# A change to a kernel

A Trainium2 kernel in Tile. Each change is traced through the code before it is run; then its result is given, and at the end why.

## The inputs

From the reference program:

~~~python
D_MODEL = 1024
BATCH = 1
SEQ = 512
DEPTH = 2
HEAD_DIM = 64
ROPE_THETA = 10000.0
NORM_EPS = 1e-6
D_FF = 4 * D_MODEL
Q_BLOCK = 128
A_HEADS = D_MODEL // (2 * HEAD_DIM)
IDX_HEADS = 4
DSA_TOPK = 256
B_HEADS = D_MODEL // (2 * HEAD_DIM)
B_KV_GROUPS = 2
CMP_BLOCK = 32
CMP_STRIDE = 16
CMP_HIDDEN = 256
SLC_BLOCK = 64
SLC_TOPN = 16
WINDOW = 512
C_HEADS = D_MODEL // (2 * HEAD_DIM)
EVEN_SPLITS = (A_HEADS * HEAD_DIM, HEAD_DIM, HEAD_DIM, IDX_HEADS * HEAD_DIM, HEAD_DIM, IDX_HEADS, B_HEADS * HEAD_DIM, 6 * B_KV_GROUPS * HEAD_DIM, 3 * B_HEADS)
EVEN_IN = sum(EVEN_SPLITS)
EVEN_MIX = (A_HEADS + B_HEADS) * HEAD_DIM
ODD_MIX = C_HEADS * 2 * HEAD_DIM
ODD_IN = 3 * ODD_MIX
kernel_name = 'hybrid_dsa_nsa_diffattn_trunk'
_drawn_inputs = setup_inputs
def setup_inputs(seed: int = 0) -> dict:
    key = jax.random.key(seed)
    ks = jax.random.split(key, 16)
    ne = (DEPTH + 1) // 2
    no = DEPTH // 2
    def nrm(k, shape, fan_in):
        return jax.random.normal(k, shape, jnp.float32) * (fan_in ** -0.5)
    def gain(k, shape):
        return 1.0 + 0.05 * jax.random.normal(k, shape, jnp.float32)
    return {
        'x': jax.random.normal(ks[0], (BATCH, SEQ, D_MODEL), jnp.float32),
        'mix_norm_g': gain(ks[1], (DEPTH, D_MODEL)),
        'mlp_norm_g': gain(ks[2], (DEPTH, D_MODEL)),
        'even_w_in': nrm(ks[3], (ne, D_MODEL, EVEN_IN), D_MODEL),
        'even_cmp_pe': 0.02 * jax.random.normal(ks[4], (ne, 2, CMP_BLOCK, HEAD_DIM), jnp.float32),
        'even_cmp_w1': nrm(ks[5], (ne, 2, CMP_BLOCK * HEAD_DIM, CMP_HIDDEN), CMP_BLOCK * HEAD_DIM),
        'even_cmp_w2': nrm(ks[6], (ne, 2, CMP_HIDDEN, HEAD_DIM), CMP_HIDDEN),
        'even_w_out': nrm(ks[7], (ne, EVEN_MIX, D_MODEL), EVEN_MIX),
        'odd_w_in': nrm(ks[8], (no, D_MODEL, ODD_IN), D_MODEL),
        'odd_lambda': 0.1 * jax.random.normal(ks[9], (no, 4, HEAD_DIM), jnp.float32),
        'odd_subln_g': gain(ks[10], (no, 2 * HEAD_DIM)),
        'odd_w_out': nrm(ks[11], (no, ODD_MIX, D_MODEL), ODD_MIX),
        'mlp_w_up': nrm(ks[12], (DEPTH, D_MODEL, D_FF), D_MODEL),
        'mlp_w_down': nrm(ks[13], (DEPTH, D_FF, D_MODEL), D_FF),
        'final_norm_g': gain(ks[14], (D_MODEL,)),
    }
def setup_inputs(seed=0):
    import zlib
    import numpy as np
    out = dict(_drawn_inputs(seed))
    spreads = {}
    factors = {'even_cmp_pe': 8.0, 'odd_lambda': 8.0}
    for name, (base, spread) in spreads.items():
        noise = np.random.default_rng([zlib.crc32(name.encode()), seed]).standard_normal(out[name].shape)
        drawn = base * np.exp(spread * noise) if base else spread * noise
        out[name] = jnp.asarray(drawn.astype(out[name].dtype))
    for name, factor in factors.items():
        out[name] = (out[name] * factor).astype(out[name].dtype)
    return out
~~~

## The kernel

This version passes the check below. Parts that the changes do not touch are left out, as marked.

~~~python
import math
from contextlib import ExitStack
import concourse.bass as bass
import concourse.tile as tile
from concourse import mybir
from concourse._compat import with_exitstack
from concourse.masks import make_identity
F32 = mybir.dt.float32
F32R = mybir.dt.float32r
BF = mybir.dt.bfloat16
AF = mybir.ActivationFunctionType
OP = mybir.AluOpType
AX = mybir.AxisListType
T, D, FF = 512, 1024, 4096
NT, ND = 4, 8
EPS = 1e-6
BIG = 1.0e30
LAMBDA_INIT = 0.8 - 0.6 * math.exp(-0.3)
# ... lines 19 to 74 stand in the diff
        split(wh, wl, raw, eng)
        return wh, wl
    def mm3(o, ah, al, bh, bl, start, stop):
        nc.tensor.matmul(o, ah, bh, start=start, stop=False)
        nc.tensor.matmul(o, ah, bl, start=False, stop=False)
        nc.tensor.matmul(o, al, bh, start=False, stop=stop)
    def rstd_of(src):
        ss = small.tile([128, NT, 2], F32, name="ss")
        for c in range(2):
            for t in range(NT):
                junk = small.tile([128, 512], BF, name="junk", bufs=1)
                nc.scalar.activation(junk, src[:, t, c * 512:(c + 1) * 512], AF.Square,
                                     accum_out=ss[:, t, c:c + 1])
        v = small.tile([128, NT], F32, name="v")
        nc.vector.tensor_tensor(v, ss[:, :, 0], ss[:, :, 1], op=OP.add)
        nc.vector.tensor_scalar(v, v, 1.0 / D, EPS, op0=OP.mult, op1=OP.add)
        ln = small.tile([128, NT], F32, name="ln")
        nc.scalar.activation(ln, v, AF.Ln)
        r0 = small.tile([128, NT], F32, name="r0")
# ... lines 94 to 97 left out
        nc.vector.tensor_scalar(q, q, -0.5, 1.5, op0=OP.mult, op1=OP.add)
        r = small.tile([128, NT], F32, name="r")
        nc.vector.tensor_tensor(r, r0, q, op=OP.mult)
        return r
    def xtiles():
        return [xpool.tile([128, 2, T], F32R, name="x4", tag="x4") for _ in range(8)]
    def xsl(xt, lo, c, sl=slice(None)):
        return xt[2 * (c // 2) + lo][:, c % 2, sl]
    def trans_in(g0):
        xt = xtiles()
        for c in range(ND):
            ps = bank()
            for t in range(NT):
                nc.tensor.transpose(ps[:, t * 128:(t + 1) * 128], h[:, t, c * 128:(c + 1) * 128], ident)
            g = gcol[:, g0 + c:g0 + c + 1]
            xh, xl = xsl(xt, 0, c), xsl(xt, 1, c)
            nc.scalar.activation(xh, ps, AF.Copy, scale=g)
# ... lines 115 to 121 stand in the diff
                kk = 2 * kb + k
                for t in range(NT):
                    s = slice(t * 128, (t + 1) * 128)
                    mm3(o[t][:, :n], xsl(xt, 0, k0 + kk, s), xsl(xt, 1, k0 + kk, s), wh[:, k], wl[:, k],
                        kk == 0, kk == nk - 1)
        return o
    def out_proj(xt, k0, nk, W, eng=None):
        for c in range(2):
            o = gemm_tok(xt, k0, nk, W, c * 512, 512, eng)
# ... lines 131 to 138 stand in the diff
        with tc.tile_pool(name=f"mlp{layer}", bufs=2) as mp:
            for half in range(2):
# ... lines 141 to 147 stand in the diff
                            kk = 2 * kb + k
                            for f in range(4):
                                s = slice(f * 128, (f + 1) * 128)
                                mm3(o[f], wh[:, k, s], wl[:, k, s], xsl(xt, 0, kk), xsl(xt, 1, kk),
                                    kk == 0, kk == ND - 1)
                    uh = mp.tile([128, 4, T], F32R, name="uh", bufs=4)
                    ul = mp.tile([128, 4, T], F32R, name="ul", bufs=4)
                    for f in range(4):
                        ru = mp.tile([128, T], F32, name="ru")
                        nc.scalar.activation(ru, o[f], AF.Relu)
                        v = mp.tile([128, T], F32, name="vu")
                        nc.vector.tensor_tensor(v, o[f], ru, op=OP.mult)
# ... lines 160 to 166 stand in the diff
                            kk = 2 * kb + k
                            uh, ul = us[kk // 4]
                            for t in range(NT):
                                s = slice(t * 128, (t + 1) * 128)
                                mm3(o[t], uh[:, kk % 4, s], ul[:, kk % 4, s], wh[:, k], wl[:, k],
                                    kk == 0, kk == 15)
                    for t in range(NT):
                        hs = h[:, t, c * 512:(c + 1) * 512]
                        nc.vector.scalar_tensor_tensor(hs, o[t], r2[:, t:t + 1], hs, op0=OP.mult, op1=OP.add)
    def tables(r):
        tq = small.tile([128, 2, NT, 2, 32], F32, name="tq", bufs=1)
        tk = small.tile([128, 2, NT, 2, 32], F32, name="tk", bufs=1)
        for t in range(NT):
            rt = r[:, t:t + 1]
            nc.vector.tensor_scalar(tk[:, 0, t], cs[:, 0, t, None, :].to_broadcast([128, 2, 32]), rt, None,
                                    op0=OP.mult)
            nc.vector.tensor_scalar(tk[:, 1, t, 0], cs[:, 1, t], rt, -1.0, op0=OP.mult, op1=OP.mult)
            nc.vector.tensor_scalar(tk[:, 1, t, 1], cs[:, 1, t], rt, None, op0=OP.mult)
        nc.vector.tensor_scalar(tq, tk, -0.125, None, op0=OP.mult)
        return tq, tk
# ... lines 187 to 194 stand in the diff
        for s in range(2):
            nc.vector.tensor_tensor(t2[:, :, s * 32:(s + 1) * 32], v[:, :, 1 - s],
# ... lines 197 to 229 stand in the diff
        tq, tk = tables(r)
# ... lines 231 to 291 stand in the diff
                nc.gpsimd.memset(xc[c][64:, :, T - 16:].bitcast(F32), 0.0)
            o = gemm_tok(xt, 0, ND, w_in0, 1476, 512, nc.gpsimd)
            for t in range(NT):
                ro = rope(tp, o[t], 8, tk, t)
                put_k(tp, ro[:, 4:6], ks, t)
                for g in range(2):
                    put_v(o[t][:, 384 + g * 64:448 + g * 64], t, vb[g], 0)
                for c in range(2):
                    xab = t2([128, 2, 2, 64], name="xab")
                    pc = pet[:, c][:, None].to_broadcast([128, 2, 2, 64])
                    if c == 0:
                        nc.vector.tensor_tensor(xab, ro[:, 0:2, None, :].to_broadcast([128, 2, 2, 64]), pc, op=OP.add)
                    else:
                        for a in range(2):
                            nc.vector.scalar_tensor_tensor(
                                xab[:, :, a], o[t][:, 128:256].rearrange("p (g d) -> p g d", g=2), r[:, t:t + 1],
                                pet[:, c, a][:, None, :].to_broadcast([128, 2, 64]), op0=OP.mult, op1=OP.add)
                    cst = t2([128, 2, 2, 128], F32R, name="cst")
                    split(cst[:, 0].rearrange("p g e -> p (g e)"), cst[:, 1].rearrange("p g e -> p (g e)"),
                          xab.rearrange("p g a d -> p (g a d)"))
                    ps = bank(F32R)
                    for i in range(4):
                        nc.tensor.transpose(ps[:, tsl(i)], cst[:, i // 2, i % 2], ident_r)
                    pv = ps.rearrange("p (i q) -> p i q", i=4).bitcast(F32)
                    nc.scalar.copy(xc[c][:64, :, tsl(t)], pv[:64])
                    if t == 0:
                        nc.scalar.copy(xc[c][64:, :, 0:112], pv[64:, :, 16:])
                    else:
                        nc.scalar.copy(xc[c][64:, :, t * 128 - 16:t * 128 + 112], pv[64:])
            o = gemm_tok(xt, 0, ND, w_in0, 1988, 280, nc.gpsimd)
            for t in range(NT):
                ro = rope(tp, o[t], 2, tk, t)
                put_k(tp, ro, kw, t)
                for g in range(2):
                    put_v(o[t][:, 128 + g * 64:192 + g * 64], t, vb[g], 1)
                sg = small.tile([128, 24], F32, name="sg")
                nc.vector.tensor_scalar(sg, o[t][:, 256:280], r[:, t:t + 1], None, op0=OP.mult)
                nc.scalar.activation(sg, sg, AF.Exp, scale=-1.0)
                nc.vector.tensor_scalar(sg, sg, 1.0, None, op0=OP.add)
                nc.vector.reciprocal(gate[:, t].rearrange("p g j b -> p (g j b)"), sg)
            qb = [q4(), q4()]
            o = gemm_tok(xt, 0, ND, w_in0, 964, 512, nc.gpsimd)
# ... lines 334 to 345 stand in the diff
                    wl = wpool.tile([128, 4, 256], F32R, name="wl", tag="wl")
                    split(wh, wl, raw, nc.gpsimd)
                    for k in range(4):
                        l = lb * 4 + k
                        xv = xc[c].rearrange("p (a g) t -> p a (g t)", a=2)
                        sl = slice(l, 2 * T, 16)
                        mm3(ps[:64, :256], xv[:, 0, sl], xv[:, 1, sl], wh[:, k], wl[:, k], l == 0, l == 15)
                y = ps[:64, :256]
                u = t2([128, 256], name="gu")
                nc.scalar.activation(u[:64], y, AF.Square)
                nc.vector.tensor_scalar(u[:64], u[:64], 0.044715, 1.0, op0=OP.mult, op1=OP.add)
                nc.vector.tensor_tensor(u[:64], u[:64], y, op=OP.mult)
                e = t2([128, 256], name="ge")
                nc.scalar.activation(e[:64], u[:64], AF.Exp, scale=-GELU_C)
# ... lines 360 to 375 stand in the diff
                else:
# ... lines 377 to 397 stand in the diff
                sm = small.tile([128, 4], F32, name="sm", bufs=6)
                P = []
                for b in range(4 // hb):
                    s = bank()
# ... lines 402 to 411 stand in the diff
                                             accum_out=sm[:, j:j + 1])
                        P.append(e[:, i])
                rs = small.tile([128, 4], F32, name="rs", bufs=6)
                nc.vector.tensor_scalar(rs, sm, 1e-30, None, op0=OP.max)
                nc.vector.reciprocal(rs, rs)
                if gt is not None:
                    nc.vector.tensor_tensor(rs, rs, gt, op=OP.mult)
# ... lines 419 to 441 stand in the diff
                e = t2([128, 4, 32], name="ec")
                nc.vector.tensor_tensor(e, sv, nm[:, :, None].to_broadcast([128, 4, 32]), op=OP.subtract)
                nc.scalar.activation(e, e, AF.Exp, scale=-1.0)
                rs = small.tile([128, 4], F32, name="rs", bufs=6)
                nc.vector.tensor_reduce(rs, e, axis=AX.X, op=OP.add)
                nc.vector.tensor_scalar(rs, rs, 1e-30, None, op0=OP.max)
                nc.vector.reciprocal(rs, rs)
                nc.vector.tensor_tensor(rs, rs, gate[:, qt, g, :, 0], op=OP.mult)
                nc.vector.tensor_tensor(e, e, rs[:, :, None].to_broadcast([128, 4, 32]), op=OP.mult)
                pst = t2([128, 4, 3, 32], F32R, name="pst")
# ... lines 452 to 471 stand in the diff
                n = (t + 1) * 128
                sc = score[t]
                for _ in range(16):
                    m8 = small.tile([128, 8], F32, name="m8")
                    nc.vector.max(m8, sc)
                    nc.vector.match_replace(sc, m8, sc, -3.4e38)
                bias[t] = ep.tile([128, n], BF, name=f"bias{t}")
                nc.vector.tensor_scalar(bias[t], sc, -3.2e38, BIG, op0=OP.is_gt, op1=OP.mult)
            qa = [q4(), q4()]
            o = gemm_tok(xt, 0, ND, w_in0, 0, 512, nc.gpsimd)
# ... lines 482 to 505 stand in the diff
            nc.gpsimd.dma_start(lamb, lam[None].to_broadcast([128, 4, 64]))
            lt = op.tile([128, 2, 64], F32, name="lt")
            nc.vector.tensor_tensor(lt, lamb[:, 0::2], lamb[:, 1::2], op=OP.mult)
            ls = op.tile([128, 2], F32, name="ls")
            nc.vector.tensor_reduce(ls, lt, axis=AX.X, op=OP.add)
            nc.scalar.activation(ls, ls, AF.Exp)
            nlam = op.tile([128, 1], F32, name="nlam")
            nc.vector.tensor_tensor(nlam, ls[:, 1:2], ls[:, 0:1], op=OP.subtract)
            nc.vector.tensor_scalar(nlam, nlam, -LAMBDA_INIT, None, op0=OP.add)
# ... lines 515 to 517 left out
            ones = op.tile([128, 128], F32, name="ones")
            nc.vector.memset(ones, 1.0)
# ... lines 520 to 537 stand in the diff
                    nc.scalar.activation(vh[:, t], o[t], AF.Copy, scale=r[:, t:t + 1])
                    nc.vector.scalar_tensor_tensor(vl[:, t], o[t], r[:, t:t + 1], vh[:, t].bitcast(F32), op0=OP.mult,
                                                   op1=OP.subtract)
                return q, k, vh, vl
            def head(j, q, k, vh, vl, oh, ol):
                A = []
                for qt in range(NT):
                    n = (qt + 1) * 128
                    hb = 2 if qt < 2 else 1
                    nm = small.tile([128, 2], F32, name="nm", bufs=6)
                    sm = small.tile([128, 2], F32, name="sm", bufs=6)
                    es = []
                    for b in range(2 // hb):
                        s = bank()
# ... lines 552 to 562 stand in the diff
                                                 scale=-1.0, accum_out=sm[:, c:c + 1])
                            es.append(e[:, i])
                    rs = small.tile([128, 2], F32, name="rs", bufs=6)
                    nc.vector.tensor_scalar(rs, sm, 1e-30, None, op0=OP.max)
                    nc.vector.reciprocal(rs, rs)
                    nc.vector.tensor_tensor(rs[:, 1:2], rs[:, 1:2], nlam, op=OP.mult)
# ... lines 569 to 586 stand in the diff
                nc.tensor.matmul(pss, ones_r, sh, start=True, stop=False)
# ... lines 588 to 594 stand in the diff
            ot = xtiles()
            for j in range(4):
                head(j, *p, xsl(ot, 0, j), xsl(ot, 1, j))
            p = project(1)
            for j in range(4):
                head(j, *p, xsl(ot, 0, 4 + j), xsl(ot, 1, 4 + j))
            out_proj(ot, 0, 4, w_out1, nc.gpsimd)
            out_proj(ot, 4, 4, w_out1, nc.gpsimd)
    if upto >= 1 and upto != 50:
        even()
    if upto >= 2:
        mlp(0)
    if upto >= 3 and upto != 50:
# ... lines 608 to 614 stand in the diff
        nc.vector.scalar_tensor_tensor(h[:, t], h[:, t], r[:, t:t + 1], gb, op0=OP.mult, op1=OP.mult)
        nc.sync.dma_start(out[0, t * 128:(t + 1) * 128], h[:, t])
# ... lines 617 to 620 left out
_OUTS = [((1, 512, 1024), 'float32')]
def _shape_constants():
# ... lines 623 to 634 stand in the diff
    from concourse.bass_utils import run_bass_kernel_spmd as _run
    nc = _bacc.Bacc("TRN2", target_bir_lowering=False, num_devices=1)
    arrays, args = {}, []
    def put(name, a):
        a = _np.ascontiguousarray(a)
        arrays[f"in_{name}_dram"] = a
        args.append(nc.dram_tensor(f"in_{name}_dram", a.shape, mybir.dt.from_np(a.dtype), kind="ExternalInput").ap())
# ... lines 642 to 646 left out
    for i, (shape, dtype) in enumerate(_OUTS):
        dt = mybir.dt.from_np(_np.dtype(dtype))
        args.append(nc.dram_tensor(f"out_{i}_dram", shape, dt, kind="ExternalOutput").ap())
# ... lines 650 to 653 left out
~~~

## The check

Each version is built for the chip and then run in the instruction-level simulator with its race detector on. The run must end, and the outputs must be finite and agree with the reference within bounds. A version can fail by a data race, a semaphore race, a deadlock, NaN or inf, wrong values, a read of memory that it has not written, or a refusal by the build. The simulator fills memory that was never written with NaN and refuses most reads of bytes that still belong to an earlier tile. Tile gives a tile its slot at its first write; tiles of one tag take their slots in the order in which the code first writes them, while other ready work may be reordered; a deadlock over slots is found when the kernel is built.

## Change 1, to the kernel above

~~~diff
--- before.py
+++ after.py
@@ -19,56 +19,48 @@
 GELU_C = 2.0 * math.sqrt(2.0 / math.pi)
 @with_exitstack
 def trunk_kernel(ctx, tc, x, mix_g, mlp_g, w_in0, pe, cw1, cw2, w_out0, w_in1, lam, sub_g, w_out1,
-                 w_up, w_down, fin_g, cos_d, sin_d, causal_d, cmpmask_d, out, upto=99):
+                 w_up, w_down, fin_g, const_d, out, upto=99):
     nc = tc.nc
     consts = ctx.enter_context(tc.tile_pool(name="consts", bufs=1))
     small = ctx.enter_context(tc.tile_pool(name="small", bufs=4))
-    xpool = ctx.enter_context(tc.tile_pool(name="xpool", bufs=10))
+    xpool = ctx.enter_context(tc.tile_pool(name="xpool", bufs=12))
     wpool = ctx.enter_context(tc.tile_pool(name="wpool", bufs=2))
-    psum = ctx.enter_context(tc.tile_pool(name="psum", bufs=8, space=bass.MemoryType.PSUM))
-    nc.scalar.preload_act_table_set("natural_log_exp_and_others")
-    def bank(dt=F32):
-        return psum.tile([128, 512], dt, name="ps", tag="ps")
+    psum = ctx.enter_context(tc.tile_pool(name="psum", bufs=1, space=bass.MemoryType.PSUM))
+    def bank(dt=F32, tag="s"):
+        return psum.tile([128, 512], dt, name="ps" + tag, tag=tag, bufs={"g": 4, "s": 2, "pt": 1, "o": 1}[tag])
+    cst = consts.tile([128, 1024], F32, name="cst")
+    nc.scalar.dma_start(cst, const_d)
+    ident, causal_f = cst[:, 0:128], cst[:, 128:256]
+    cmpm_f = cst[:, 256:384]
+    cs = cst[:, 384:640].rearrange("p (a t j) -> p a t j", a=2, t=NT)
+    sel = cst[:32, 640:896].rearrange("p (a q) -> p a q", a=2)
+    gv = consts.tile([32, 128], F32, name="gv")
+    nc.scalar.dma_start(gv[0:16], mix_g.rearrange("l (c p) -> (l c) p", p=128))
+    nc.scalar.dma_start(gv[16:32], mlp_g.rearrange("l (c p) -> (l c) p", p=128))
     h = consts.tile([128, NT, D], F32, name="h")
     xr = x[0].rearrange("(t p) d -> p t d", p=128)
     for c in range(4):
         nc.sync.dma_start(h[:, :, c * 256:(c + 1) * 256], xr[:, :, c * 256:(c + 1) * 256])
-    gv = consts.tile([32, 128], F32, name="gv")
-    for i in range(2):
-        nc.gpsimd.dma_start(gv[16 * i:16 * i + 8], mix_g[i].rearrange("(c p) -> c p", p=128))
-        nc.gpsimd.dma_start(gv[16 * i + 8:16 * i + 16], mlp_g[i].rearrange("(c p) -> c p", p=128))
-    cs = consts.tile([128, 2, NT, 32], F32, name="cs")
-    nc.gpsimd.dma_start(cs[:, 0], cos_d.rearrange("(t p) j -> p t j", p=128))
-    nc.gpsimd.dma_start(cs[:, 1], sin_d.rearrange("(t p) j -> p t j", p=128))
-    ident = consts.tile([128, 128], F32, name="ident")
-    make_identity(nc, ident)
+    nc.scalar.preload_act_table_set("natural_log_exp_and_others")
     ident_r = consts.tile([128, 128], F32R, name="ident_r")
     nc.vector.tensor_copy(ident_r, ident)
     ident_b = consts.tile([128, 128], BF, name="ident_b")
     nc.vector.tensor_copy(ident_b, ident)
     eps = consts.tile([128, 1], F32, name="eps")
     nc.vector.memset(eps, EPS)
-    gps = bank()
+    causal_b = consts.tile([128, 128], BF, name="causal_b")
+    nc.vector.tensor_scalar(causal_b, causal_f, BIG, None, op0=OP.mult)
+    cmpm_b = consts.tile([128, NT, 32], BF, name="cmpm_b")
+    nc.vector.tensor_scalar(cmpm_b.rearrange("p t n -> p (t n)"), cmpm_f, BIG, None, op0=OP.mult)
+    gps = bank(tag="o")
     nc.tensor.transpose(gps[:, :32], gv, ident[:32, :32])
     gcol = consts.tile([128, 32], F32, name="gcol")
     nc.vector.tensor_copy(gcol, gps[:, :32])
-    causal_f = consts.tile([128, 128], F32, name="causal_f")
-    nc.gpsimd.dma_start(causal_f, causal_d)
-    causal_b = consts.tile([128, 128], BF, name="causal_b")
-    nc.vector.tensor_scalar(causal_b, causal_f, BIG, None, op0=OP.mult)
-    caus01 = consts.tile([128, 128], F32, name="caus01")
-    nc.vector.tensor_scalar(caus01, causal_f, -1.0, 1.0, op0=OP.mult, op1=OP.add)
-    causfill = consts.tile([128, 128], F32, name="causfill")
-    nc.vector.tensor_scalar(causfill, causal_f, -3.0e38, None, op0=OP.mult)
-    cmpm_f = consts.tile([128, NT, 32], F32, name="cmpm_f")
-    nc.gpsimd.dma_start(cmpm_f, cmpmask_d.rearrange("(t p) n -> p t n", p=128))
-    cmpm_b = consts.tile([128, NT, 32], BF, name="cmpm_b")
-    nc.vector.tensor_scalar(cmpm_b, cmpm_f, BIG, None, op0=OP.mult)
     def split(dst_h, dst_l, src, eng=None):
         nc.scalar.copy(dst_h, src)
         (eng or nc.vector).tensor_tensor(dst_l, src, dst_h.bitcast(F32), op=OP.subtract)
     def wblock(W, k0, c0, n, eng=None, kc=2):
-        raw = wpool.tile([128, kc, n], F32, name="wraw", tag="wraw", bufs=3)
+        raw = wpool.tile([128, kc, n], F32, name="wraw", tag="wraw", bufs=2)
         nc.sync.dma_start(raw, W[k0 * 128:(k0 + kc) * 128, c0:c0 + n].rearrange("(k p) n -> p k n", p=128))
         wh = wpool.tile([128, kc, n], F32R, name="wh", tag="wh")
         wl = wpool.tile([128, kc, n], F32R, name="wl", tag="wl")
@@ -115,7 +107,7 @@
             nc.vector.scalar_tensor_tensor(xl, ps, g, xh.bitcast(F32), op0=OP.mult, op1=OP.subtract)
         return xt
     def gemm_tok(xt, k0, nk, W, c0, n, eng=None):
-        o = [bank() for _ in range(NT)]
+        o = [bank(tag="g") for _ in range(NT)]
         for kb in range(nk // 2):
             wh, wl = wblock(W, k0 + 2 * kb, c0, n, eng)
             for k in range(2):
@@ -131,8 +123,12 @@
             for t in range(NT):
                 hs = h[:, t, c * 512:(c + 1) * 512]
                 nc.vector.tensor_tensor(hs, o[t], hs, op=OP.add)
+    alt = [0]
+    def banks4():
+        alt[0] ^= 1
+        return [bank(tag=g) for g in (("g", "g", "g", "g") if alt[0] else ("s", "s", "pt", "o"))]
     def mlp(layer):
-        xt = trans_in(16 * layer + 8)
+        xt = trans_in(16 + 8 * layer)
         r = rstd_of(h)
         r2 = small.tile([128, NT], F32, name="r2")
         nc.vector.tensor_tensor(r2, r, r, op=OP.mult)
@@ -141,7 +137,7 @@
                 us = []
                 for fg in range(4):
                     c0 = (half * 4 + fg) * 512
-                    o = [bank() for _ in range(4)]
+                    o = banks4()
                     for kb in range(ND // 2):
                         wh, wl = wblock(w_up[layer], 2 * kb, c0, 512)
                         for k in range(2):
@@ -160,7 +156,7 @@
                         split(uh[:, f], ul[:, f], v)
                     us.append((uh, ul))
                 for c in range(2):
-                    o = [bank() for _ in range(NT)]
+                    o = banks4()
                     for kb in range(8):
                         wh, wl = wblock(w_down[layer], half * 16 + 2 * kb, c * 512, 512)
                         for k in range(2):
@@ -187,8 +183,8 @@
     def rope(pool, ps, nh, tab, t):
         n = nh * 64
         v = ps[:, :n].rearrange("p (a s j) -> p a s j", s=2, j=32)
-        t1 = pool.tile([128, nh, 64], F32, name="t1", tag="t2")
-        t2 = pool.tile([128, nh, 64], F32, name="t2", tag="t2")
+        t1 = pool.tile([128, nh, 64], F32, name="t1", tag="r")
+        t2 = pool.tile([128, nh, 64], F32, name="t2", tag="r")
         nc.vector.tensor_tensor(t1, ps[:, :n].rearrange("p (a e) -> p a e", e=64),
                                 tab[:, 0, t].rearrange("p s j -> p (s j)")[:, None, :].to_broadcast([128, nh, 64]),
                                 op=OP.mult)
@@ -197,33 +193,44 @@
                                     tab[:, 1, t, s][:, None, :].to_broadcast([128, nh, 32]), op=OP.mult)
         nc.vector.tensor_tensor(t1, t1, t2, op=OP.add)
         return t1
-    def stage(pool, o, nh):
-        st = pool.tile([128, nh, 2, 64], F32R, name="st", tag="t2")
-        split(st[:, :, 0], st[:, :, 1], o)
-        return st
     def tsl(t):
         return slice(t * 128, (t + 1) * 128)
-    def put_q(pool, o, dst, t):
-        st = stage(pool, o, 4)
+    def reserve(tl):
+        return tl, nc.gpsimd.memset(tl[:, 0, 0:1].bitcast(F32), 0.0)
+    def after(res, ins):
+        tc.add_manual_dep(ins.ins, res.ins.name,
+                          mybir.DependencyInfo(mybir.DependencyClass.NoSync, mybir.DependencyReason.DATA),
+                          reason="the destination is free")
+    def put_q(pool, o, dst, t, kind, res=None):
+        st = pool.tile([128, 4, 2, 64], F32R, name="st", tag="r")
+        if kind == 2:
+            sv = st.rearrange("p (a b) s d -> p a (b s) d", b=2)
+            ov = o.rearrange("p (a b) d -> p a b d", b=2)
+            split(sv[:, :, 0:4:3], sv[:, :, 1:3], ov)
+        else:
+            split(st[:, :, kind], st[:, :, 1 - kind], o)
         ps = bank(F32R)
         for j in range(4):
-            nc.tensor.transpose(ps[:, tsl(j)], st[:, j].rearrange("p a d -> p (a d)"), ident_r)
+            i = nc.tensor.transpose(ps[:, tsl(j)], st[:, j].rearrange("p a d -> p (a d)"), ident_r)
+            if res is not None and j == 0:
+                after(res, i)
         nc.scalar.copy(dst[:, :, tsl(t)], ps.rearrange("p (j q) -> p j q", j=4).bitcast(F32))
-    def put_k(pool, o, dst, t):
-        st = pool.tile([128, 2, 2, 2, 64], F32R, name="st", tag="t2")
-        ob = o[:, :, None, :].to_broadcast([128, 2, 2, 64])
-        for a in range(2):
-            nc.scalar.copy(st[:, a, 0], ob[:, a])
-            nc.vector.tensor_tensor(st[:, a, 1], ob[:, a], st[:, a, 0].bitcast(F32), op=OP.subtract)
+    def put_k(pool, o, dst, t, res=None):
+        st = pool.tile([128, 3, 2, 64], F32R, name="st", tag="r")
+        nc.scalar.copy(st[:, 0:2], o[:, :, None, :].to_broadcast([128, 2, 2, 64]))
+        nc.vector.tensor_tensor(st[:, 2], o, st[:, 0:2, 0].bitcast(F32), op=OP.subtract)
         ps = bank(F32R)
-        for j in range(4):
-            nc.tensor.transpose(ps[:, tsl(j)], st[:, j // 2, j % 2].rearrange("p a d -> p (a d)"), ident_r)
-        nc.scalar.copy(dst[:, :, tsl(t)], ps.rearrange("p (j q) -> p j q", j=4).bitcast(F32))
-    def qk(o, q, kh, kl, mo=None, mask=None):
-        nc.tensor.matmul(o, q, kh, start=True, stop=False)
+        for j in range(3):
+            i = nc.tensor.transpose(ps[:, tsl(j)], st[:, j].rearrange("p a d -> p (a d)"), ident_r)
+            if res is not None and j == 0:
+                after(res, i)
+        nc.scalar.copy(dst[:, :, tsl(t)], ps[:, :384].rearrange("p (j q) -> p j q", j=3).bitcast(F32))
+    def qk(o, q, k, i, ks, mo=None, mask=None):
+        half = slice(64 * i, 64 * i + 64)
+        nc.tensor.matmul(o, q, k[:, i, ks], start=True, stop=False)
         if mo is not None:
             nc.tensor.matmul(mo, ident_b, mask, start=False, stop=False)
-        nc.tensor.matmul(o, q, kl, start=False, stop=True)
+        nc.tensor.matmul(o, q[half], k[half, 2, ks], start=False, stop=True)
     def even():
         xt = trans_in(0)
         r = rstd_of(h)
@@ -231,61 +238,63 @@
         with ExitStack() as es:
             ep = es.enter_context(tc.tile_pool(name="ep", bufs=1))
             q4p = es.enter_context(tc.tile_pool(name="q4p", bufs=4))
-            tp = es.enter_context(tc.tile_pool(name="tp", bufs=13))
-            def t2(shape, dt=F32, name="tt"):
-                return tp.tile(shape, dt, name=name, tag="t2")
+            tp = es.enter_context(tc.tile_pool(name="tp", bufs=4))
+            def t2(shape, dt=F32, name="tt", tag="t2"):
+                return tp.tile(shape, dt, name=name, tag=tag, bufs={"t2": 3, "e": 6, "p": 4}[tag])
             def q4(dt=F32R):
                 return q4p.tile([128, 4, T], dt, name="q4", tag="q4")
-            kai = ep.tile([128, 4, T], F32R, name="kai")
-            ks = ep.tile([128, 4, T], F32R, name="ks")
-            kw = ep.tile([128, 4, T], F32R, name="kw")
-            va = ep.tile([128, 17, 64], F32R, name="va")
-            vb = [ep.tile([128, 33, 64], F32R, name=f"vb{g}") for g in range(2)]
-            for vt in (va, vb[0], vb[1]):
-                nc.gpsimd.memset(vt[:, 0::2].bitcast(F32), 0.0)
+            kai = ep.tile([128, 3, T], F32R, name="kai")
+            ks = ep.tile([128, 3, T], F32R, name="ks")
+            kw = ep.tile([128, 3, T], F32R, name="kw")
+            va = ep.tile([128, 8, 64], F32R, name="va")
+            vb = [ep.tile([128, 16, 64], F32R, name=f"vb{g}") for g in range(2)]
             wi = ep.tile([128, NT, 4], F32, name="wi")
             gate = ep.tile([128, NT, 2, 4, 3], F32, name="gate")
+            pe_s = ep.tile([32, 2, 64], F32, name="pe_s")
+            nc.scalar.dma_start(pe_s, pe.rearrange("c l d -> l c d"))
             pet = ep.tile([128, 2, 2, 64], F32, name="pet")
+            pps = bank(tag="o")
             for c in range(2):
                 for a in range(2):
-                    for p in range(8):
-                        nc.gpsimd.dma_start(pet[p * 16:(p + 1) * 16, c, a], pe[c, a * 16:(a + 1) * 16])
-            w2 = ep.tile([128, 2, 2, 2, 64], F32, name="w2")
-            for c in range(2):
-                for a in range(2):
-                    nc.gpsimd.dma_start(w2[:, c, :, a], cw2[c].rearrange("(k p) d -> p k d", p=128))
+                    nc.tensor.matmul(pps[:, (2 * c + a) * 64:(2 * c + a + 1) * 64], sel[:, a], pe_s[:, c], start=True,
+                                     stop=True)
+            nc.vector.tensor_copy(pet.rearrange("p c a d -> p (c a d)"), pps[:, :256])
+            w2 = ep.tile([128, 4, 64], F32, name="w2")
+            nc.scalar.dma_start(w2, cw2.rearrange("c (k p) d -> p (c k) d", p=128))
             kcd = ep.tile([128, 2, 2, 32], F32R, name="kcd")
-            vcd = ep.tile([96, 2, 3, 64], F32R, name="vcd")
-            nc.gpsimd.memset(vcd.bitcast(F32), 0.0)
+            vcd = ep.tile([96, 2, 64], F32R, name="vcd")
             def put_v(ps, t, vt, v):
-                b = 1 + (v * NT + t) * 4
+                b = (v * NT + t) * 2
                 rt = r[:, t:t + 1]
                 nc.scalar.activation(vt[:, b], ps, AF.Copy, scale=rt)
-                nc.vector.scalar_tensor_tensor(vt[:, b + 2], ps, rt, vt[:, b].bitcast(F32), op0=OP.mult,
+                nc.vector.scalar_tensor_tensor(vt[:, b + 1], ps, rt, vt[:, b].bitcast(F32), op0=OP.mult,
                                                op1=OP.subtract)
             qi = q4()
-            o = gemm_tok(xt, 0, ND, w_in0, 512, 452, nc.gpsimd)
+            o = gemm_tok(xt, 0, ND, w_in0, 512, 452)
             for t in range(NT):
                 ro = rope(tp, o[t], 7, tk, t)
-                put_q(tp, ro[:, 2:6], qi, t)
+                put_q(tp, ro[:, 2:6], qi, t, 1)
                 put_k(tp, ro[:, 0:7:6], kai, t)
                 put_v(o[t][:, 64:128], t, va, 0)
                 nc.vector.tensor_scalar(wi[:, t], o[t][:, 448:452], r[:, t:t + 1], None, op0=OP.mult)
             score = {}
             for t in range(1, NT):
                 n = (t + 1) * 128
-                sc = t2([128, n], name="sc")
+                sc = ep.tile([128, n], F32, name=f"sc{t}")
                 for j in range(4):
                     ps = bank()
-                    qk(ps[:, :n], qi[:, j, tsl(t)], kai[:, 2, :n], kai[:, 3, :n])
+                    qk(ps[:, :n], qi[:, j, tsl(t)], kai, 1, slice(0, n))
                     rel = t2([128, n], name="rel")
                     nc.scalar.activation(rel, ps[:, :n], AF.Relu)
                     if j == 0:
                         nc.vector.tensor_scalar(sc, rel, wi[:, t, 0:1], None, op0=OP.mult)
                     else:
                         nc.vector.scalar_tensor_tensor(sc, rel, wi[:, t, j:j + 1], sc, op0=OP.mult, op1=OP.add)
-                nc.vector.tensor_tensor(sc[:, t * 128:], sc[:, t * 128:], caus01, op=OP.mult)
-                nc.vector.tensor_tensor(sc[:, t * 128:], sc[:, t * 128:], causfill, op=OP.add)
+                cz = small.tile([128, 128], F32, name="cz", bufs=1)
+                nc.vector.tensor_scalar(cz, causal_f, -1.0, 1.0, op0=OP.mult, op1=OP.add)
+                nc.vector.tensor_tensor(sc[:, t * 128:], sc[:, t * 128:], cz, op=OP.mult)
+                nc.vector.scalar_tensor_tensor(sc[:, t * 128:], causal_f, -3.0e38, sc[:, t * 128:], op0=OP.mult,
+                                               op1=OP.add)
                 score[t] = sc
             xc = [q4(), q4()]
             for c in range(2):
@@ -334,12 +343,12 @@
             for t in range(NT):
                 ro = rope(tp, o[t], 8, tq, t)
                 for g in range(2):
-                    put_q(tp, ro[:, 4 * g:4 * g + 4], qb[g], t)
+                    put_q(tp, ro[:, 4 * g:4 * g + 4], qb[g], t, g)
             for c in range(2):
                 ps = bank()
                 wv = cw1[c].rearrange("(a l d) f -> a d l f", a=2, d=64)
                 for lb in range(4):
-                    raw = wpool.tile([128, 4, 256], F32, name="wraw", tag="wraw", bufs=3)
+                    raw = wpool.tile([128, 4, 256], F32, name="wraw", tag="wraw", bufs=2)
                     for a in range(2):
                         nc.sync.dma_start(raw[64 * a:64 * a + 64], wv[a, :, 4 * lb:4 * lb + 4])
                     wh = wpool.tile([128, 4, 256], F32R, name="wh", tag="wh")
@@ -360,16 +369,17 @@
                 nc.vector.tensor_scalar(e[:64], e[:64], 1.0, None, op0=OP.add)
                 nc.vector.reciprocal(e[:64], e[:64])
                 nc.vector.tensor_tensor(e[:64], e[:64], y, op=OP.mult)
-                ps2 = bank()
+                ps2 = bank(tag="o")
                 for k in range(2):
                     nc.tensor.transpose(ps2[:, k * 64:k * 64 + 64], e[:64, tsl(k)], ident[:64, :64])
                 yT = t2([128, 2, 64], name="yT")
                 nc.scalar.copy(yT.rearrange("p k n -> p (k n)"), ps2[:, :128])
-                ps3 = bank()
+                ps3 = bank(tag="o")
                 if c == 0:
-                    for k in range(2):
-                        nc.tensor.matmul(ps3[:, :64], w2[:, c, k].rearrange("p a d -> p (a d)"), yT[:, k],
-                                         start=k == 0, stop=k == 1)
+                    for a in range(2):
+                        for k in range(2):
+                            nc.tensor.matmul(ps3[64 * a:64 * a + 64, :64], w2[:, 2 * c + k], yT[:, k],
+                                             start=k == 0, stop=k == 1)
                     pk = ps3[:, :64].rearrange("p (g n) -> p g n", g=2)
                     nc.scalar.copy(kcd[:, 0], pk)
                     nc.vector.tensor_tensor(kcd[:, 1], pk, kcd[:, 0].bitcast(F32), op=OP.subtract)
@@ -377,21 +387,22 @@
                     for g in range(2):
                         pg = ps3[:32, 64 * g:64 * g + 64]
                         for k in range(2):
-                            nc.tensor.matmul(pg, yT[:, k, 32 * g:32 * g + 32], w2[:, c, k, 0], start=k == 0,
+                            nc.tensor.matmul(pg, yT[:, k, 32 * g:32 * g + 32], w2[:, 2 * c + k], start=k == 0,
                                              stop=k == 1)
                     for g in range(2):
                         pg = ps3[:32, 64 * g:64 * g + 64]
-                        nc.scalar.copy(vcd[:32, g, 1], pg)
-                        nc.scalar.copy(vcd[64:, g, 1], pg)
-                        nc.vector.tensor_tensor(vcd[32:64, g, 1], pg, vcd[:32, g, 1].bitcast(F32), op=OP.subtract)
+                        nc.scalar.copy(vcd[:32, g], pg)
+                        nc.scalar.copy(vcd[64:, g], pg)
+                        nc.vector.tensor_tensor(vcd[32:64, g], pg, vcd[:32, g].bitcast(F32), op=OP.subtract)
             ot = xtiles()
-            SLOT = (0, 2, 1, 3)
             def finish(po, c0, qt):
-                v = po[:, :256].rearrange("p (c q) -> p c q", c=2)
-                oh = ot[c0][:, :, tsl(qt)]
-                nc.scalar.copy(oh, v)
-                nc.vector.tensor_tensor(ot[c0 + 1][:, :, tsl(qt)], v, oh.bitcast(F32), op=OP.subtract)
-            def attend(po, first, last, qs, k, kcol, vt, v, qt, bias, gt):
+                v = po[:64].rearrange("p (c b q) -> p c b q", c=2, b=2)
+                for b in range(2):
+                    half = slice(64 * b, 64 * b + 64)
+                    oh = ot[c0][half, :, tsl(qt)]
+                    nc.scalar.copy(oh, v[:, :, b])
+                    nc.vector.tensor_tensor(ot[c0 + 1][half, :, tsl(qt)], v[:, :, b], oh.bitcast(F32), op=OP.subtract)
+            def attend(po, first, last, qs, k, ki, vt, v, qt, bias, gt):
                 n = (qt + 1) * 128
                 hb = (4, 2, 1, 1)[qt]
                 nm = small.tile([128, 4], F32, name="nm", bufs=6)
@@ -402,10 +413,10 @@
                     for i in range(hb):
                         si = s[:, i * n:(i + 1) * n]
                         mo, mask = (si[:, qt * 128:], causal_b) if bias is None else (si, bias)
-                        qk(si, qs[:, b * hb + i, tsl(qt)], k[:, kcol, :n], k[:, kcol + 1, :n], mo, mask)
+                        qk(si, qs[:, b * hb + i, tsl(qt)], k, ki, slice(0, n), mo, mask)
                     nc.vector.tensor_reduce(nm[:, b * hb:(b + 1) * hb], s[:, :hb * n].rearrange("p (i n) -> p i n", i=hb),
                                             axis=AX.X, op=OP.min)
-                    e = t2([128, hb, n], name="e")
+                    e = t2([128, hb, n], name="e", tag="e")
                     for i in range(hb):
                         j = b * hb + i
                         nc.scalar.activation(e[:, i], s[:, i * n:(i + 1) * n], AF.Exp, bias=nm[:, j:j + 1], scale=-1.0,
@@ -419,23 +430,20 @@
                 for j in range(4):
                     nc.vector.tensor_scalar(P[j], P[j], rs[:, j:j + 1], None, op0=OP.mult)
                 for kb in range(qt + 1):
-                    ps = bank()
+                    ps = bank(tag="pt")
                     for i in range(4):
-                        nc.tensor.transpose(ps[:, tsl(i)], P[SLOT[i]][:, tsl(kb)], ident)
-                    ph, pl = t2([128, 512], F32R, name="ph"), t2([128, 512], F32R, name="pl")
+                        nc.tensor.transpose(ps[:, tsl(i)], P[i][:, tsl(kb)], ident)
+                    ph, pl = t2([128, 512], F32R, name="ph", tag="p"), t2([128, 512], F32R, name="pl", tag="p")
                     split(ph, pl, ps)
-                    b = 1 + (v * NT + kb) * 4
-                    for par in range(2):
-                        vh, vl = [vt[:, z - par:z - par + 2].rearrange("p a d -> p (a d)") for z in (b, b + 2)]
-                        c = slice(par * 256, par * 256 + 256)
-                        st = first and kb == 0 and par == 0
-                        en = last and kb == qt and par == 1
-                        mm3(po[:, :256], vh, vl, ph[:, c], pl[:, c], st, en)
+                    b = (v * NT + kb) * 2
+                    mm3(po[:64], vt[:, b], vt[:, b + 1], ph, pl, first and kb == 0, last and kb == qt)
             def compressed(po, g, qt):
                 s = bank()
                 sv = s[:, :128].rearrange("p (j n) -> p j n", j=4)
                 for j in range(4):
-                    qk(sv[:, j], qb[g][:, j, tsl(qt)], kcd[:, 0, g], kcd[:, 1, g], sv[:, j], cmpm_b[:, qt])
+                    nc.tensor.matmul(sv[:, j], qb[g][:, j, tsl(qt)], kcd[:, 0, g], start=True, stop=False)
+                    nc.tensor.matmul(sv[:, j], ident_b, cmpm_b[:, qt], start=False, stop=False)
+                    nc.tensor.matmul(sv[:, j], qb[g][:, j, tsl(qt)], kcd[:, 1, g], start=False, stop=True)
                 nm = small.tile([128, 4], F32, name="nm", bufs=6)
                 nc.vector.tensor_reduce(nm, sv, axis=AX.X, op=OP.min)
                 nc.vector.tensor_scalar(nm, nm, 0.1 * BIG, None, op0=OP.min)
@@ -452,20 +460,18 @@
                 for a in range(2):
                     nc.scalar.copy(pst[:, :, a], e)
                 nc.vector.tensor_tensor(pst[:, :, 2], e, pst[:, :, 0].bitcast(F32), op=OP.subtract)
-                ps = bank(F32R)
+                ps = bank(F32R, "pt")
                 for i in range(4):
-                    nc.tensor.transpose(ps[:96, tsl(i)], pst[:, SLOT[i]].rearrange("p a n -> p (a n)"), ident_r)
+                    nc.tensor.transpose(ps[:96, tsl(i)], pst[:, i].rearrange("p a n -> p (a n)"), ident_r)
                 pc = t2([128, 512], F32R, name="pc")
                 nc.scalar.copy(pc[:96], ps[:96].bitcast(F32))
-                for par in range(2):
-                    nc.tensor.matmul(po[:, :256], vcd[:, g, 1 - par:3 - par].rearrange("p a d -> p (a d)"),
-                                     pc[:96, par * 256:par * 256 + 256], start=par == 0, stop=False)
+                nc.tensor.matmul(po[:64], vcd[:, g], pc[:96], start=True, stop=False)
             for g in range(2):
                 for qt in range(NT):
-                    po = bank()
+                    po = bank(tag="o")
                     compressed(po, g, qt)
-                    attend(po, False, False, qb[g], ks, 2 * g, vb[g], 0, qt, None, gate[:, qt, g, :, 1])
-                    attend(po, False, True, qb[g], kw, 2 * g, vb[g], 1, qt, None, gate[:, qt, g, :, 2])
+                    attend(po, False, False, qb[g], ks, g, vb[g], 0, qt, None, gate[:, qt, g, :, 1])
+                    attend(po, False, True, qb[g], kw, g, vb[g], 1, qt, None, gate[:, qt, g, :, 2])
                     finish(po, 4 + 2 * g, qt)
             bias = {}
             for t in range(1, NT):
@@ -482,24 +488,24 @@
             for t in range(NT):
                 ro = rope(tp, o[t], 8, tq, t)
                 for g in range(2):
-                    put_q(tp, ro[:, 4 * g:4 * g + 4], qa[g], t)
+                    put_q(tp, ro[:, 4 * g:4 * g + 4], qa[g], t, 0)
             for qt in range(NT):
                 for g in range(2):
-                    po = bank()
+                    po = bank(tag="o")
                     attend(po, True, True, qa[g], kai, 0, va, 0, qt, bias.get(qt), None)
                     finish(po, 2 * g, qt)
             out_proj(ot, 4, 4, w_out0, nc.gpsimd)
             out_proj(ot, 0, 4, w_out0, nc.gpsimd)
     def odd():
-        xt = trans_in(16)
+        xt = trans_in(8)
         r = rstd_of(h)
         tq, tk = tables(r)
         with ExitStack() as es:
             op = es.enter_context(tc.tile_pool(name="op", bufs=1))
-            q4p = es.enter_context(tc.tile_pool(name="q4o", bufs=10))
-            tp = es.enter_context(tc.tile_pool(name="to", bufs=14))
-            def t2(shape, dt=F32, name="tt"):
-                return tp.tile(shape, dt, name=name, tag="t2")
+            q4p = es.enter_context(tc.tile_pool(name="q4o", bufs=5))
+            tp = es.enter_context(tc.tile_pool(name="to", bufs=4))
+            def t2(shape, dt=F32, name="tt", tag="t2"):
+                return tp.tile(shape, dt, name=name, tag=tag, bufs={"t2": 4, "e": 7, "p": 4}[tag])
             def q4():
                 return q4p.tile([128, 4, T], F32R, name="q4", tag="q4")
             lamb = op.tile([128, 4, 64], F32, name="lamb")
@@ -520,18 +526,18 @@
             ones_r = op.tile([128, 128], F32R, name="ones_r")
             nc.vector.tensor_copy(ones_r, ones)
             def project(hf):
-                q = [q4(), q4()]
+                q, qres = zip(*[reserve(q4()) for _ in range(2)])
                 o = gemm_tok(xt, 0, ND, w_in1, hf * 512, 512, nc.gpsimd)
                 for t in range(NT):
                     ro = rope(tp, o[t], 8, tq, t)
                     for g in range(2):
-                        put_q(tp, ro[:, 4 * g:4 * g + 4], q[g], t)
-                k = [q4() for _ in range(4)]
+                        put_q(tp, ro[:, 4 * g:4 * g + 4], q[g], t, 2, qres[g])
+                k, kres = zip(*[reserve(q4p.tile([128, 3, T], F32R, name="k3", tag="k3", bufs=4)) for _ in range(4)])
                 o = gemm_tok(xt, 0, ND, w_in1, 1024 + hf * 512, 512, nc.gpsimd)
                 for t in range(NT):
                     ro = rope(tp, o[t], 8, tk, t)
                     for g in range(4):
-                        put_k(tp, ro[:, 2 * g:2 * g + 2], k[g], t)
+                        put_k(tp, ro[:, 2 * g:2 * g + 2], k[g], t, kres[g])
                 vh, vl = q4(), q4()
                 o = gemm_tok(xt, 0, ND, w_in1, 2048 + hf * 512, 512, nc.gpsimd)
                 for t in range(NT):
@@ -552,11 +558,11 @@
                         for i in range(hb):
                             c = b * hb + i
                             si = s[:, i * n:(i + 1) * n]
-                            qk(si, q[j // 2][:, 2 * (j % 2) + c, tsl(qt)], k[j][:, 2 * c, :n], k[j][:, 2 * c + 1, :n],
-                               si[:, qt * 128:], causal_b)
+                            qk(si, q[j // 2][:, 2 * (j % 2) + c, tsl(qt)], k[j], c, slice(0, n), si[:, qt * 128:],
+                               causal_b)
                         nc.vector.tensor_reduce(nm[:, b * hb:(b + 1) * hb],
                                                 s[:, :hb * n].rearrange("p (i n) -> p i n", i=hb), axis=AX.X, op=OP.min)
-                        e = t2([128, hb, n], name="e")
+                        e = t2([128, hb, n], name="e", tag="e")
                         for i in range(hb):
                             c = b * hb + i
                             nc.scalar.activation(e[:, i], s[:, i * n:(i + 1) * n], AF.Exp, bias=nm[:, c:c + 1],
@@ -569,18 +575,20 @@
                     nc.vector.tensor_scalar(es[0], es[0], rs[:, 0:1], None, op0=OP.mult)
                     nc.vector.scalar_tensor_tensor(es[0], es[1], rs[:, 1:2], es[0], op0=OP.mult, op1=OP.add)
                     A.append(es[0])
-                po = bank()
+                po = bank(tag="o")
                 for kb in range(NT):
                     n = (NT - kb) * 128
-                    ps = bank()
+                    ps = bank(tag="pt")
                     for qt in range(kb, NT):
                         nc.tensor.transpose(ps[:, tsl(qt - kb)], A[qt][:, tsl(kb)], ident)
-                    ph, pl = t2([128, n], F32R, name="ph"), t2([128, n], F32R, name="pl")
+                    ph, pl = t2([128, n], F32R, name="ph", tag="p"), t2([128, n], F32R, name="pl", tag="p")
                     split(ph, pl, ps[:, :n])
                     v = slice(j * 128, j * 128 + 128)
                     mm3(po[:, kb * 128:], vh[:, kb, v], vl[:, kb, v], ph, pl, kb == 0, kb == NT - 1)
+                oc = t2([128, T], name="oc")
+                nc.scalar.copy(oc, po)
                 sq = t2([128, T], name="sq")
-                nc.scalar.activation(sq, po, AF.Square)
+                nc.scalar.activation(sq, oc, AF.Square)
                 sh, sl = t2([128, T], F32R, name="sh"), t2([128, T], F32R, name="sl")
                 split(sh, sl, sq, nc.gpsimd)
                 pss = bank()
@@ -588,7 +596,7 @@
                 nc.tensor.matmul(pss, ones_r, sl, start=False, stop=True)
                 nc.scalar.activation(sq, pss, AF.Ln, scale=1.0 / 128, bias=eps)
                 nc.scalar.activation(sq, sq, AF.Exp, scale=-0.5)
-                nc.vector.tensor_tensor(sq, po, sq, op=OP.mult)
+                nc.vector.tensor_tensor(sq, oc, sq, op=OP.mult)
                 nc.scalar.activation(oh, sq, AF.Copy, scale=subg)
                 nc.vector.scalar_tensor_tensor(ol, sq, subg, oh.bitcast(F32), op0=OP.mult, op1=OP.subtract)
             p = project(0)
@@ -608,7 +616,7 @@
         odd()
     if upto >= 4:
         mlp(1)
-    gb = wpool.tile([128, D], F32, name="gb", tag="wraw", bufs=3)
+    gb = wpool.tile([128, D], F32, name="gb", tag="wraw", bufs=2)
     nc.sync.dma_start(gb, fin_g[None, :].to_broadcast([128, D]))
     r = rstd_of(h)
     for t in range(NT):
@@ -623,12 +631,17 @@
     import numpy as np
     inv = np.float32(1.0) / np.power(10000.0, np.arange(0, 64, 2) / 64.0).astype(np.float32)
     ang = (np.arange(512, dtype=np.float32)[:, None] * inv[None, :]).astype(np.float64)
+    cos, sin = np.cos(ang).astype(np.float32), np.sin(ang).astype(np.float32)
     k = np.arange(128)
-    causal = (k[None, :] > k[:, None]).astype(np.float32)
-    n = np.arange(32)
-    cmpm = ((16 * n + 31)[None, :] > np.arange(512)[:, None]).astype(np.float32)
-    return {'cos': np.cos(ang).astype(np.float32), 'sin': np.sin(ang).astype(np.float32),
-            'causal': causal, 'cmpmask': cmpm}
+    c = np.zeros((128, 1024), np.float32)
+    c[:, 0:128] = np.eye(128)
+    c[:, 128:256] = k[None, :] > k[:, None]
+    t = np.arange(512).reshape(4, 128).T
+    c[:, 256:384] = ((16 * np.arange(32) + 31)[None, None, :] > t[:, :, None]).reshape(128, 128)
+    c[:, 384:640] = np.stack([a.reshape(4, 128, 32).transpose(1, 0, 2) for a in (cos, sin)], 1).reshape(128, 256)
+    for a in range(2):
+        c[:32, 640 + 128 * a:768 + 128 * a] = np.arange(32)[:, None] == a * 16 + k[None, :] % 16
+    return {'consts': c}
 def kernel(**inputs):
     import numpy as _np
     import concourse.bacc as _bacc
~~~

### Trace

1. The hunks, in order.
- Setup: one `cst` tile `[128,1024]`; `gv` reordered; `xpool` 10→12; PSUM tags g:4, s:2, pt:1, o:1; `wraw` 3→2.
- `gemm_tok` takes tag g. `banks4` alternates gggg and s,s,pt,o. `mlp` uses gain offset `16 + 8*layer`.
- `rope`, `put_q` and `put_k` stage under tag r. `put_q` gains `kind`, K gets 3 slots, `qk` gets a 64-row second matmul, and `reserve`/`after` are new.
- `even`: tags r:4, t2:3, e:6, p:4; compact V; `pet` by matmul; `sc` moves to `ep`.
- Compression: `ps2` and `ps3` take tag o; `w2` is no longer duplicated.
- `finish`, `attend` and `compressed` use `po[:64]` with 512 columns.
- `odd`: `q4o` has 5 slots, k3 has 4, `oc` is new.
- Host constants are packed.

2. Gains and constants. `gv` rows 0-15 hold mix layers 0 and 1, rows 16-31 hold mlp. The offsets 0, 8, 16, 24 match `trans_in(0)`, `trans_in(8)` and `16 + 8*layer`. The host `t[p,tt] = tt*128+p` gives `cmpm` as (t n) and `cs` as (a t j), as the views expect. `sel[l,a,q]` is 1 where l = a*16 + q%16, so `pps[q]` = `pe[c, a*16+q%16]`, the old `pet`. Each of the four matmuls is `start=True, stop=True`, so cleared bits harm nothing. How `const_d` is passed lies in lines 642-646, which are left out.

3. Q/K halves. `put_k`: `st[:,0:2]` holds [hi|hi] for heads 0 and 1; `st[:,2]` holds [lo0|lo1]. `qk` with i=0 needs q hi in partitions 0-63, and i=1 needs it in 64-127. `kind` 0 writes hi to s=0, and `kind` 1 writes hi to s=1. `qi` uses kind 1 with `kai,1`; `qa` uses kind 0 with `kai,0`; `qb[g]` uses kind g with `ks,g`. Kind 2: `0:4:3` selects indices 0 (b0,s0) and 3 (b1,s1) for hi, and `1:3` selects (b0,s1) and (b1,s0) for lo. Head `2*(j%2)+c` has b=c, which matches `k[j], c`. Only the lo·lo term is dropped. In `compressed`, `kcd` is duplicated over both halves by the `a` loop, so the order of the q halves does not matter.

4. Row tiles in one bank. `nc.tensor.matmul(o, q[half], k[half, 2, ks], ...)` has K=64 and both operands start at 0 or 64. The Trainium skill, "PSUM — Partial Sum Buffer", states that different row tiles of one tiling mode must not write one bank together. In `head` at qt=0, the i=0 matmul on rows 0-63 and the i=1 matmul on rows 64-127 share bank `s`. Two full-array matmuls sit between them (`k[:, i, ks]` and the mask), so the two row tiles are not neighbours. Each 64-row matmul does directly follow a full-row write to the same bank, and the Trainium skill does not say whether that pair collides. This remains a possible race, not a shown one.

5. PSUM slots total 4+2+1+1 = 8 banks. Tag o: `gps`, `pps`, `ps2` (freed by the `yT` copy) and then `ps3`. In compression `ps` (s) is freed once `e*y` is computed. In `attend`, each `s` is freed by its Exp, which needs an e slot: at most 4 per call against 6. `po` holds o while only s and pt are requested. MLP calls `banks4` 12 times per layer, and each set is freed by Relu/`vu` or by the residual add.

6. Tag r, even layer, second projection (4 slots). `ro` (t1) stays live across `put_k` and the `xab` add, `t2` frees after the add, and `st` takes one slot. `st` frees at its transposes, which need an s bank, which the ACT copy into `ks` frees. `xab` and `cst` use t2 (3 slots) and two are live. The inner `cst` is local to `even`, and `sel` is a view taken earlier.

7. `q4p` in even, 4 slots: `qi`, `xc0`, `xc1`, `qb0`, and then `qb1` needs `qi` freed. The score loop frees it using s banks. Could later `put_q` transposes hold both s banks while waiting for `qb1`'s slot? s tiles are first written in code order, so all score banks come first and `qi` frees without them. `qa0` and `qa1` take the `xc` slots, which compression frees. Their s tiles come after those of the qb attention, and that attention needs neither r nor g.

8. `xpool`, 12 slots, even. `xt` holds 8 until the `qa` gemm, which leaves 4. `finish(po, 4+2*g, qt)` first writes `ot[4..7]`, exactly 4 tiles. `ot[0..3]` are written only after the `qa` gemm frees `xt`. The count fits with no spare slot.

9. `xpool` and `q4o`, odd. `project(0)` takes q0, q1, vh, vl, 4 of 5 slots. The heads j=0..3 write `ot[0..3]`, again 4 free x slots. In `project(1)`, the memset of q0' takes slot 5, and q1' waits until head 1 frees q0. vh' waits for q1 (freed in head 3), and vl' waits for vh (freed at the end of head 3). k' tiles wait for `k[j]`. Do the heads need anything these waiters hold? The waiters hold g banks, weight tiles and r slots, while the heads use s, pt, o, e, p and t2, and their s tiles precede those of `project(1)`. `ot[4..7]` need `xt` freed, which the V gemm of `project(1)` does once the g banks from the K gemm drain.

10. Direction of `after`. The call is `add_manual_dep(ins.ins, res.ins.name, ...)` with the reason "the destination is free". If the transpose follows the memset, the edge only adds order. If it ran the other way, the memset would follow the first transposes of t=0..3, while the t=0 copy overwrites the memset's byte and so follows the memset. With 2 s banks, the third transpose would wait for that copy, which forms a cycle. `issue_after` adds its edge from the later instruction to the earlier one, and that reading gives the first direction. The memset byte `[:,0,0:1]` is overwritten by the t=0 copy under the same tile.

11. t2 in `head`, 4 slots: `oc`, `sq`, `sh` and `sl` are all live, exactly 4. Tag e: at qt=0,1 one tile each stays in `A`; at qt=2,3 two each, at most 6 against 7. `es[0]` and `es[1]` both start at partition 0.

12. Output layout. `po[:64]` columns are (head i, q) with i = 2c+b. `finish` writes head 2c+b to partitions 64b of chunk c of `ot[c0]`, which is feature (2c+b)*64, as `xsl` reads it. The subtract takes `v` from PSUM and one SBUF input, so the rule on two SBUF quadrants is not engaged. `vcd` rows hi/lo/hi pair with `pst` hi/hi/lo, and all 96 rows are written. `va` uses b+1 ≤ 7 and `vb` ≤ 15, with no padding left unwritten. For `c == 0` the two `ps3` groups lie in disjoint quadrants. `po` starts once, in `compressed` or at `first and kb == 0`.

13. SBUF per partition, KiB. Common: consts 16+4+about 2 = 22; xpool 48; wpool 8+8+8 = 24; small about 6; total 100. MLP: `uh` and `ul` 64, `ru` and `vu` 8, total 172. Even: ep 18+10+4.5+about 6 = 38.5, q4 32, tp 8+6+12+8 = 34, total about 205. That is within 5 KiB of about 208, so bytes follow. ep: 18432 (K) + 10240 (V) + 64 + 384 + 512 + 1024 + 1024 + 512 + 512 + 4608 (`sc`) + 2304 (`bias`) = 39616. consts: 16384+4096+512+512+256+32+256+256+128 = 22432. small: junk 1024, `tq`/`tk` 4096, `cz` 512, `sg` 384, roughly 2000 for the small statistics = 8016. Sum: 22432+8016+49152+24576+39616+32768+34816 = 211376, under about 212,800 by about 1.4 KiB. Odd: q4 40960, k3 24576, tp 8192+8192+14336+8192 = 38912, op about 2700, common 104176, total about 211300. It also fits narrowly.

14. Weighing. No certain fault was found. The possible ones, in the order met, are SBUF space (about 1.4 KiB spare), a slot cycle at build (steps 9 and 10), and the 64-row matmul in a shared bank. The riskiest new access is `q[half]` against `k[half, 2, ks]`, closed for values by the `kind` argument of `put_q`. The forecast is a narrow pass.

Verdict before the run: it passes the check (chance of passing: 57 in 100).

### Result

The version failed with a data race.

~~~text
PsumBankConflict: PSUM bank conflict (core 0): PE WRITE(pss_7132) and the earlier PE WRITE(pss_7132) both use PSUM bank 2, partitions 0-31, and nothing orders them: the earlier instruction is PE instruction #3933 and engine PE is only synchronized with PE instructions through #3878. PSUM collision: two Tensor Engine matmuls from different row tiles (stationary operands at SBUF partitions 0 and 64, tiling mode 64x128) write the same PSUM bank quadrant (partitions 0-127 and 0-127) without ordering. The PE array runs different row tiles of one tiling mode concurrently; on trn2 this is NRT error 1004 (PSUM_COLLISION) at 4 or more fp32 columns per matmul and silently wrong sums at 1-2 columns.
Prior Instruction I-7135 :  PE Matmult out=[dt.float32@pss_7132_set:[[512, 128], [1, 128]]] in=[dt.float32r@k3_6704_set+1024:[[1536, 64], [1, 128]], dt.float32r@q4_6480_set:[[2048, 64], [1, 128]]] start_tensor_calc=False stop_tensor_calc=True tile_size=(64, 128) tile_position=(0, 0) 
Current Instruction I-7138 :  PE Matmult out=[dt.float32@pss_7132_set+128:[[512, 128], [1, 128]]] in=[dt.float32r@k3_6704_set+99328:[[1536, 64], [1, 128]], dt.float32r@q4_6480_set+131584:[[2048, 64], [1, 128]]] start_tensor_calc=False stop_tensor_calc=True tile_size=(64, 128) tile_position=(64, 0)  update:S[PE_49]+=6
~~~

## Trying a fix

Step 4 found this pair in `head`: I-7135 is the 64-row matmul at (0, 0), I-7138 the one at (64, 0), 128 fp32 columns further in `pss_7132`, bank 2. The full-array matmuls between supply no semaphore wait, so each row tile needs its own bank, also at qt=1.

~~~diff
--- before.py
+++ after.py
@@ -550,5 +550,5 @@
                 for qt in range(NT):
                     n = (qt + 1) * 128
-                    hb = 2 if qt < 2 else 1
+                    hb = 1
                     nm = small.tile([128, 2], F32, name="nm", bufs=6)
                     sm = small.tile([128, 2], F32, name="sm", bufs=6)
~~~

With `hb = 1` every score tile in `head` holds one c, hence one row tile; a reused s bank waits for its readers. `attend` keeps one `ki` per bank and the score loop always uses 1, so neither mixes row tiles. Tag e now peaks at 3 kept plus 2 new, 5 of 7 slots, and its slot size stays 2 KiB. The two s banks suffice. What remains is a fault later in `odd` or `mlp(1)`, or a value error, that the race hid. Chance of passing: 86 in 100.

The patched version passed the check.

The run confirms that one row tile per score bank removes the report and that slots and values hold; the patched version was not run on a chip. The patch cures the fault and gives up the shared bank and single reduce at qt=0,1. "each row tile needs its own bank" is too strong: a wait between them would also order them. "peaks at 3 kept plus 2 new" is only the least one head needs; tiles not yet freed can fill all 7.

## Why change 1 failed

The deciding rule is in the Trainium skill, "PSUM — Partial Sum Buffer": different row tiles may not access one bank at the same time, and software must synchronise them. Before the change, `qk` used only full 128-row operands, so sharing a bank was harmless.

An overlap at this width gives error 1004 on a chip. Matmuls start and end in program order, but that alone does not rule out an overlap, because different row tiles can run concurrently. Whether these two would overlap on a chip with the full-array matmuls between them is not shown by the run.

The trace in hindsight. Step 4 found this pair and released it: "Two full-array matmuls sit between them", "so the two row tiles are not neighbours". It took separation in the issue queue for ordering, while the rule it cited asks software to synchronise row tiles that share a bank. It then moved its suspicion to the full-row and 64-row pair, which the message does not report. Step 14 listed the shared bank last, although its list is not "in the order met" as it says, since step 4 came first. It called the 64-row access the riskiest and closed it "for values" only, which says nothing about ordering.

The space and slot worries did not occur, since the build passed. Step 11's "at most 6 against 7" holds for one head as an upper bound: 1+1+2+2 = 6 if every `es[1]` stays, and 1+1+1+2 = 5 if the `es[1]` of qt=2 has been freed. With `hb = 1` one head's bound is 8 unless `es[1]` frees, and the patched version passed.

To carry over. When a change adds matmuls whose operands fill only a row tile, of 64 or 32 rows, list per PSUM bank and 32-partition quadrant which operand start partitions write it. If two different row tiles of one tiling mode, such as 0 and 64 here, write the same quadrant of one bank with no wait or explicit drain between them, count it as a conflict even when full-array matmuls lie in between.
